# A change to a kernel

A Trainium2 kernel in Tile for eight cores. Each change is traced through the code before it is run; then its result is given, and at the end why.

## The inputs

From the reference program:

~~~python
D_MODEL = 1024
BATCH = 1
SEQ = 1024
DEPTH = 2
CHUNK = 64
NORM_EPS = 1e-6
A_HEAD_DIM = 64
A_WIDTH = D_MODEL // 2
A_HEADS = A_WIDTH // A_HEAD_DIM
A_DECAY_LORA = 64
A_ICLR_LORA = 64
A_VRES_LORA = 32
A_GATE_LORA = 128
A_GN_EPS = 64e-5
B_HEAD_DIM = 128
B_WIDTH = D_MODEL // 2
B_HEADS = B_WIDTH // B_HEAD_DIM
B_CONV = 4
EVEN_IN = 3 * A_WIDTH + 4 * B_WIDTH + 2 * B_HEADS
MIX_WIDTH = A_WIDTH + B_WIDTH
C_HEAD_DIM = 64
C_HEADS = D_MODEL // C_HEAD_DIM
C_WIDTH = C_HEADS * C_HEAD_DIM
C_WINDOW_CHUNKS = 8
C_MAX_REL = 256
D_FF = 4 * D_MODEL
PLE_DIM = 256
N_EVEN = (DEPTH + 1) // 2
N_ODD = DEPTH // 2
kernel_name = 'hybrid_rwkv7_gdn_chunkattn_trunk'
~~~

The reference program's inputs, by name, type and shape, before any split over the cores:

~~~text
x: bfloat16 [1, 1024, 1024]
p: bfloat16 [2, 1, 1024, 256]
norm_mix_g: bfloat16 [2, 1024]
norm_ffn_g: bfloat16 [2, 1024]
even_w_in: bfloat16 [1, 1024, 3592]
rwkv_mu_proj: bfloat16 [1, 3, 512]
rwkv_mu_lora: bfloat16 [1, 3, 1024]
rwkv_w0: bfloat16 [1, 512]
rwkv_w1: bfloat16 [1, 1024, 64]
rwkv_w2: bfloat16 [1, 64, 512]
rwkv_a0: bfloat16 [1, 512]
rwkv_a1: bfloat16 [1, 1024, 64]
rwkv_a2: bfloat16 [1, 64, 512]
rwkv_g1: bfloat16 [1, 1024, 128]
rwkv_g2: bfloat16 [1, 128, 512]
rwkv_k_k: bfloat16 [1, 512]
rwkv_k_a: bfloat16 [1, 512]
rwkv_r_k: bfloat16 [1, 8, 64]
rwkv_ln_g: bfloat16 [1, 512]
rwkv_ln_b: bfloat16 [1, 512]
rwkv_v_mu: bfloat16 [0, 1024]
rwkv_v0: bfloat16 [0, 512]
rwkv_v1: bfloat16 [0, 1024, 32]
rwkv_v2: bfloat16 [0, 32, 512]
gdn_conv_w: bfloat16 [1, 4, 1536]
gdn_a_log: bfloat16 [1, 4]
gdn_dt_bias: bfloat16 [1, 4]
gdn_norm_g: bfloat16 [1, 128]
even_w_out: bfloat16 [1, 1024, 1024]
attn_w_qkv: bfloat16 [1, 1024, 3072]
attn_q_g: bfloat16 [1, 64]
attn_k_g: bfloat16 [1, 64]
attn_rel_bias: bfloat16 [1, 16, 513]
attn_w_out: bfloat16 [1, 1024, 1024]
mlp_w1: bfloat16 [2, 1024, 4096]
mlp_w2: bfloat16 [2, 4096, 1024]
ple_w_proj: bfloat16 [2, 256, 1024]
ple_norm_g: bfloat16 [2, 1024]
ple_w_gate: bfloat16 [2, 1024, 1024]
~~~

## The kernel

This version passes the check below. Parts that the changes do not touch are left out, as marked.

~~~python
import math
import numpy as np
import concourse.bass as bass
from concourse import mybir
from concourse.kernels.custom_comms.operand import DstId, remote_transfer
from concourse.kernels.custom_comms.subchip_allgather import plan
from concourse.libnrt import PhysicalAddress, get_dma_mask_from_physical, logical_to_physical_core_id
AF = mybir.ActivationFunctionType
ALU = mybir.AluOpType
AX = mybir.AxisListType
BF = mybir.dt.bfloat16
FH = mybir.dt.float16
F32 = mybir.dt.float32
FR = mybir.dt.float32r
# ... lines 15 to 27 left out
        "rwkv_r_k": (None, MESH, None),
        "attn_rel_bias": (None, MESH, None),
    }
# ... lines 31 to 48 stand in the diff
    blk = same.astype(np.float32)
    h = np.concatenate([ident, le, lt, m1] + zms + [blk, lt, le, lt, le], 1).astype(np.float16)
    return f, h
class Emit:
    def __init__(self, tc, ins, outs):
        self.tc, self.nc, self.ins, self.outs = tc, tc.nc, ins, outs
    def dbg(self, name, ap):
# ... lines 56 to 62 left out
        nc.sync.dma_start(out=d[tuple(slice(None) for _ in shp)], in_=t[:])
    def pst(self, shape=(128, 512), dt=F32):
        if self.psx is not None:
            self.flip ^= 1
            if self.flip:
                return self.psx.tile(list(shape), dt, name="ps", tag="psx")
        return self.psp.tile(list(shape), dt, name="ps", tag="ps")
    def fill(self, ps, n, w=512):
        for _ in range(n):
            self.nc.tensor.matmul(ps[:, 0:w], self.id16, self.fillsrc[:, 0:w], start=True, stop=True)
# ... lines 73 to 91 left out
    def rms_rows(self, pool, x, gB, out, nm):
# ... lines 93 to 97 left out
        nc.vector.tensor_scalar(rs[:], ssq[:], 1.0 / 1024, 1e-6, op0=ALU.mult, op1=ALU.add)
        nc.gpsimd.tensor_tensor(rs[:], rs[:], self.mhalf[:, 0:1], op=ALU.pow)
        nc.vector.scalar_tensor_tensor(out, x, rs[:, 0:1], gB, op0=ALU.mult, op1=ALU.mult)
    def transpose8(self, src, dst):
        nc = self.nc
        ps = self.pst((128, 1024), FH)
        for k in range(8):
            nc.tensor.transpose(ps[:, k * 128:(k + 1) * 128], src[:, k * 128:(k + 1) * 128], self.id16)
        d = dst.rearrange("p k t -> p (k t)")
        nc.vector.tensor_copy(d[:, 0:512], ps[:, 0:512])
        nc.scalar.activation(d[:, 512:1024], ps[:, 512:1024], AF.Copy)
    def setup(self):
        nc, ins, cp = self.nc, self.ins, self.cp
# ... lines 111 to 113 left out
        cf = cp.tile([128, f.shape[1]], F32, name="cf")
        ch = cp.tile([128, h.shape[1]], FH, name="ch")
        self.pid = nc.partition_id()
# ... lines 117 to 128 stand in the diff
        self.mhalf = cp.tile([128, 64], F32, name="mhalf")
        nc.vector.memset(self.mhalf[:], -0.5)
        self.phalf = cp.tile([128, 8], F32, name="phalf")
        nc.vector.memset(self.phalf[:], 0.5)
        self.ones_bf = cp.tile([128, 128], BF, name="ones_bf")
# ... lines 134 to 141 stand in the diff
    def bcast_row(self, pool, src, n, nm, eng=None):
        t = pool.tile([128, n], BF, name=nm)
        (eng or self.nc.gpsimd).dma_start(out=t[:], in_=src.to_broadcast([128, n]))
        return t
    def load_a(self, pa):
# ... lines 147 to 162 left out
        with nc.allow_non_contiguous_dma("small"):
            nc.scalar.activation(self.bias[0:1, 0:1], self.bias[0:1, 0:1], AF.Copy)
# ... lines 165 to 210 left out
    def rel_bias(self, P):
        nc = self.nc
        self.bm = [self.cp.tile([128, 640], BF, name=f"bm{h}") for h in range(2)]
        for h in range(2):
            rb = self.rb[h]
            rv = P.tile([1, 768], BF, name=f"rv{h}")
            nc.gpsimd.tensor_copy(rv[:, 0:383], rb[:, 512:513].to_broadcast([1, 383]))
# ... lines 218 to 221 left out
            nc.sync.dma_start(out=sk[:, :], in_=sd[0:1, :].to_broadcast([128, 768]))
# ... lines 223 to 225 left out
    def fold(self, w, a, b, eng="v"):
        nc = self.nc
        w16 = w[:].bitcast(FH)
        for k in range(8):
            if eng[k % len(eng)] == "v":
                nc.vector.tensor_scalar(w16[:, k, a:b], w[:, k, a:b], self.g0[:, k:k + 1], None, op0=ALU.mult)
            else:
                nc.scalar.activation(w16[:, k, a:b], w[:, k, a:b], AF.Copy, scale=self.g32[:, k:k + 1])
    def front(self, pa, K, C, R):
        nc, tc, pid = self.nc, self.tc, self.pid
        B = self.B
        V, A, G = nc.vector, nc.scalar, nc.gpsimd
# ... lines 238 to 240 left out
        hT = self.hT = pa.tile([128, 8, 1026], FH, name="hT")
        self.load_a(pa)
# ... lines 243 to 251 stand in the diff
        xt = lambda c: self.xts[c // 2][:, c % 2, :]
        hns, pss = {}, {}
        def square(c):
            junk = pa.tile([128, 1024], BF, name="junk", tag="junk", bufs=1)
            A.activation(junk[:], xt(c), AF.Square, accum_out=ssq[:, c:c + 1])
        def rsq(c):
            V.tensor_scalar(rs[:, c:c + 1], ssq[:, c:c + 1], 1.0 / 1024, 1e-6, op0=ALU.mult, op1=ALU.add)
            G.tensor_tensor(rs[:, c:c + 1], rs[:, c:c + 1], self.mhalf[:, 0:1], op=ALU.pow)
# ... lines 260 to 262 left out
        def trans(c):
            ps = pss[c] = self.pst((128, 1024), FH)
            for k in range(8):
                nc.tensor.transpose(ps[:, k * 128:(k + 1) * 128], hns[c][:, k * 128:(k + 1) * 128], self.id16)
        def evac(c):
            V.tensor_copy(hT[:, :, 2 + c * 128:130 + c * 128], pss[c][:].rearrange("p (k t) -> p k t", k=8))
        def proj(w, off, n, hf, zt, pad):
# ... lines 270 to 272 left out
            return lambda: A.activation(zt[0:n, pad + hf * 512:pad + hf * 512 + 512], ps[0:n, :], AF.Copy)
# ... lines 274 to 295 left out
        g0b = g0[:].unsqueeze(1).to_broadcast([128, 3, 8])
        G.tensor_tensor(gmu[:], mul[:], g0b, op=ALU.mult)
        G.tensor_tensor(gmv[:], g0b, gmu[:], op=ALU.subtract)
        la, lb = [pa.tile([128, 2, 1024], BF, name="xt", tag="xt", bufs=4)[:].bitcast(FH).rearrange("p a (b c) -> p (a b) c", c=256) for _ in range(2)]
        for i, (a, b) in enumerate(((0, 64), (64, 128), (128, 256))):
            for dst, sc, eng in ((la, gmv, G), (lb, gmu, V)):
# ... lines 302 to 310 stand in the diff
        mf = pa.tile([128, 4], F32, name="mf")
        V.tensor_copy(mf[:, 0:2], self.mup[:])
        V.tensor_scalar(mf[:, 2:4], self.mup[:], -1.0, 1.0, op0=ALU.mult, op1=ALU.add)
        dm = pa.tile([128, 4, 128], FH, name="dm")
        for j in range(4):
            V.tensor_scalar(dm[:, j, :], self.id16, mf[:, j:j + 1], None, op0=ALU.mult)
# ... lines 317 to 336 left out
        A.activation(hm[0:64, 0:128], pl[0:64, 0:128], AF.Tanh)
        tg = pa.tile([128, 128], FH, name="tg")
        A.activation(tg[:], pl[:, 128:256], AF.Tanh, scale=0.5)
# ... lines 340 to 342 left out
        with tc.collective(replica_groups=ALL, shared_outs=[hid[:]], sems=1) as cc:
            (recv,) = cc.sems
            inc = cc.remote_dma_broadcast_einops(hid[:], hm[:], remote_sem=recv, repeat="R p f -> S p R f")
# ... lines 346 to 363 left out
        def sumsq(i, hf):
            sq = pa.tile([128, 512], BF, name="gsq", tag="gsq", bufs=2)
            V.tensor_tensor(sq[:], s[i][:, hf * 512:hf * 512 + 512], s[i][:, hf * 512:hf * 512 + 512], op=ALU.mult)
            def mm():
# ... lines 368 to 370 left out
                A.activation(ln[:, hf, :], ps[:], AF.Ln, scale=0.25, bias=self.bias[:, 0:1])
            return mm
        r, k, v = self.rk[:, :, 0:64], self.rk[:, :, 64:128], self.vg[:, :, 0:64]
        self.V = v
        self.gate = self.vg[:, :, 64:128]
        bc = lambda t: t[:].unsqueeze(1).to_broadcast([128, 8, 64])
        tt = lambda o, a, b, op: V.tensor_tensor(o, a, b, op=op)
        t1 = R.tile([128, 8, 64], FH, name="t1")
        tt(t1[:], k, bc(self.kkB), ALU.mult)
        sq = R.tile([128, 8, 64], F32, name="sq", tag="f2", bufs=2)
        A.activation(sq[:], t1[:], AF.Square)
        ev[0]()
        rn = R.tile([128, 8], F32, name="rn")
        V.tensor_reduce(rn[:], sq[:], axis=AX.X, op=ALU.add)
        V.tensor_scalar(rn[:], rn[:], 1e-6, None, op0=ALU.add)
        G.tensor_tensor(rn[:], rn[:], self.mhalf[:, 0:8], op=ALU.pow)
# ... lines 387 to 389 left out
        kah = R.tile([128, 64], F32, name="kah")
        V.tensor_scalar(kah[:], self.kaB[:], 0.5, None, op0=ALU.mult)
        kam = R.tile([128, 64], F32, name="kam")
# ... lines 393 to 401 stand in the diff
        for i in (1, 2):
            n = 64 if i == 2 else 128
            for t in range(4):
                V.tensor_scalar(dg[0:n, i * 4 + t, 0:n], self.id16[0:n, 0:n], cw32[0:n, i * 4 + t:i * 4 + t + 1], None, op0=ALU.mult)
        kk = R.tile([128, 8, 64], FH, name="kk")
        tt(kk[:], t1[:], rn[:].unsqueeze(2).to_broadcast([128, 8, 64]), ALU.mult)
# ... lines 408 to 412 left out
        for h in range(2):
            nc.tensor.matmul(psw[h][:], self.ones_bf[0:1, :], self.wa0[:].rearrange("p a b -> p (a b)"), start=True, stop=False, skip_group_check=True)
            for i in range(4):
                nc.tensor.matmul(psw[h][:, i * 128:(i + 1) * 128], hid[:, h * 4 + i, 0:128], self.wa2[:], start=False, stop=(i == 3), skip_group_check=True)
# ... lines 417 to 419 left out
        v3 = lambda ap: ap.rearrange("p (c j) -> p c j", c=8)
        sgw = R.tile([128, 8, 128], F32, name="sgw")
        for h in range(2):
            A.activation(sgw[:, h * 4:h * 4 + 4, :].rearrange("p c j -> p (c j)"), psw[h][:], AF.Tanh, scale=0.5)
        sg = R.tile([128, 8, 64], FR, name="sg")
        V.tensor_scalar(sg[:], sgw[:, :, 0:64], 0.5, 0.5, op0=ALU.mult, op1=ALU.add)
        tha = sgw[:, :, 64:128]
        ev = [proj(w16, 256, 66, 1, z[2], 3)]
# ... lines 428 to 437 stand in the diff
        tt(bb[:], kk[:], aa[:], ALU.mult)
        eG, eGn, eX, eS = [R.tile([128, 8, 64], F32, name=f"e{n}") for n in "GNXS"]
        A.activation(eX[:], v3(pe[1][:]), AF.Exp)
        A.activation(eGn[:], v3(pe[0][:]), AF.Exp, scale=-1.0)
        ba = B.tile([128, 8, 2], F32, name="ba")
        ps = self.pst()
        for c in range(8):
# ... lines 445 to 451 stand in the diff
        y = C.tile([128, 8], F32, name="gy")
        V.tensor_scalar(y[:], ba[:, :, 1], al32[:, 1:2], None, op0=ALU.add)
        ny = C.tile([128, 8], F32, name="gny")
        V.scalar_tensor_tensor(ny[:], y[:], -1.0, y[:], op0=ALU.mult, op1=ALU.min)
        A.activation(eG[:], v3(pe[0][:]), AF.Exp)
        be = self.be = K.tile([128, 8], F32, name="be")
        A.activation(be[:], ba[:, :, 0], AF.Tanh, scale=0.5)
        A.activation(ny[:], ny[:], AF.Exp)
        ea = C.tile([128, 1], F32, name="gea")
        A.activation(ea[:], al32[:, 0:1], AF.Exp)
        A.activation(eS[:], v3(pe[2][:]), AF.Exp)
        D = self.D = K.tile([64, 16], F32, name="D")
        A.activation(D[:], psd[0:64, 0:16], AF.Exp)
        At = R.tile([128, 8, 64], FR, name="At")
        V.scalar_tensor_tensor(At[:], kk[:], -1.0, eX[:], op0=ALU.mult, op1=ALU.mult)
        Bt = R.tile([128, 8, 64], FR, name="Bt")
        tt(Bt[:], bb[:], eGn[:], ALU.mult)
        t2 = R.tile([128, 8, 64], F32, name="t2", tag="f2", bufs=2)
        tt(t2[:], tha, bc(kah), ALU.mult)
        tt(t2[:], t2[:], bc(kam), ALU.add)
        k2 = self.k2 = R.tile([128, 8, 64], FH, name="k2")
        tt(k2[:], t2[:], k, ALU.mult)
        Kt = R.tile([128, 8, 64], FR, name="Kt")
        tt(Kt[:], k2[:], eGn[:], ALU.mult)
        Rt = R.tile([128, 8, 64], FR, name="Rt")
        tt(Rt[:], r, eG[:], ALU.mult)
        self.tgate = B.tile([128, 8, 64], FH, name="tgate")
        A.activation(self.tgate[:], self.gate, AF.Tanh, scale=0.5)
        R16 = self.R16 = K.tile([64, 8, 128], FH, name="R16")
        A4 = K.tile([128, 8, 4, 128], FH, name="A4")
        self.ATr, self.Arb, Aak, self.Ark = [A4[:, :, i, :] for i in range(4)]
        BTs, pps = {}, {}
        def inner_t(c):
            pps[c] = ps = self.pst()
            for i, sx in enumerate((Bt, Kt, At, Rt)):
                nc.tensor.matmul(ps[0:64, i * 128:(i + 1) * 128], sx[:, c, :], self.id32r[:], start=True, stop=True)
            BTs[c] = R.tile([64, 512], FR, name="BT", tag="BT", bufs=4)
            if c % 2 and c > 2:
                V.tensor_copy(BTs[c][:], ps[0:64, :])
            else:
                A.activation(BTs[c][:], ps[0:64, :], AF.Copy)
        def inner_m(c):
            BT = BTs[c]
            G.tensor_copy(R16[:, c, :], BT[:, 384:512].bitcast(F32))
            pm = self.pst()
            nc.tensor.matmul(pm[:, 0:256], BT[:, 0:128], BT[:, 256:512], start=True, stop=True)
            nc.tensor.matmul(pm[:, 256:512], BT[:, 128:256], BT[:, 256:512], start=True, stop=True)
            V.tensor_tensor(A4[:, c].rearrange("p a t -> p (a t)"), pm[:], self.mask4, op=ALU.mult)
        conv(2, 0)
        conv(2, 1)
        self.gg = B.tile([128, 8, 64], FH, name="gg")
        A.activation(self.gg[:], v3(psg[:]), AF.Copy)
# ... lines 504 to 506 left out
        A.activation(ny[:], ny[:], AF.Ln, bias=1.0)
# ... lines 508 to 511 left out
        V.tensor_scalar(be[:], be[:], 0.5, 0.5, op0=ALU.mult, op1=ALU.add)
        nbe = self.nbe = K.tile([128, 8], F32, name="nbe")
# ... lines 514 to 516 left out
        V.scalar_tensor_tensor(g[:], y[:], 0.0, ny[:], op0=ALU.max, op1=ALU.add)
# ... lines 518 to 525 left out
        def norm(i, hf):
            sl = slice(hf * 512, hf * 512 + 512)
            rr = pa.tile([128, 512], FH, name="thc", tag="thc", bufs=2)
            A.activation(rr[:], self.lns[1 - i][:, hf, :], AF.Exp, scale=-0.5, bias=self.bias[:, 1:2])
            V.tensor_tensor(qn[:, sl], s[i][:, sl], rr[:], op=ALU.mult)
# ... lines 531 to 542 left out
            cc.wait_inc(recv, 16, acquire=[qk[:]])
            cc.wait_inc(passed, inc, acquire=[qk[:]])
# ... lines 545 to 554 stand in the diff
            for i in range(4):
                Gs = C.tile([128, 128], FR, name="Gs", tag="Gs", bufs=4)
                V.tensor_scalar(Gs[:], self.gt32, g[:, h * 4 + i:h * 4 + i + 1], None, op0=ALU.mult)
                nc.tensor.matmul(psD[:, i * 128:i * 128 + 128], Gs[:], self.le32r[:], start=True, stop=True)
            A.activation(Dm[:, h * 4:h * 4 + 4, :].rearrange("p c t -> p (c t)"), psD[:], AF.Exp)
# ... lines 560 to 566 left out
        inner_t(7)
        inner_m(6)
# ... lines 569 to 584 stand in the diff
        for c in range(8):
            nc.tensor.matmul(ps[:, c * 64:(c + 1) * 64], Aak[:, c], v[:, c, :], start=True, stop=True)
        A.activation(XR[:, :, 64:128], ps[:].rearrange("p (c j) -> p c j", c=8), AF.Copy)
    def invert(self, C, AT, nm, act):
# ... lines 589 to 595 stand in the diff
        for c in range(8):
# ... lines 597 to 603 stand in the diff
            nc.gpsimd.memset(v4(Z, 1), 0.0)
            ps = self.pst()
            for c in range(8):
                nc.tensor.matmul(ps[:, c * 64:(c + 1) * 64], AT[:, c, :], v4(T, 0)[:, c], start=True, stop=True)
# ... lines 608 to 614 stand in the diff
                    nc.tensor.matmul(pb[:, sl], TT[:, c, :], v4(Z, 0)[:, c], start=True, stop=False)
                    nc.tensor.matmul(pb[:, sl], self.id16, v4(T, 0)[:, c], start=False, stop=True)
                nc.scalar.activation(v4(T, 0), pv(pb), AF.Copy)
                yield None
            pa = self.pst()
            for c in range(8):
                sl = slice(c * 64, (c + 1) * 64)
                nc.tensor.matmul(pa[:, sl], Z[:, c, :], v4(TT, 1)[:, c], start=True, stop=not act)
                if act:
                    nc.tensor.matmul(pa[:, sl], self.id16, v4(TT, 1)[:, c], start=False, stop=True)
            if act:
                nc.scalar.activation(v4(TT, 1), pv(pa), AF.Copy)
            else:
                nc.vector.tensor_tensor(v4(TT, 1), v4(TT, 1), pv(pa), op=ALU.add)
            yield None
        yield TT
    def rwkv_mid(self, C, TT):
        nc = self.nc
        self.WU = WU = C.tile([128, 8, 128], FH, name="WU")
        for h in range(2):
            ps = self.pst()
            for c in range(4):
# ... lines 637 to 686 stand in the diff
        out = iter(())
        H = self.H
        ps = self.rwkv_prep(0)
# ... lines 690 to 706 stand in the diff
            for _ in range(2):
                next(out, None)
# ... lines 709 to 712 left out
    def post_prep(self, C):
        nc = self.nc
        B = self.B
        bc = lambda t: t[:].unsqueeze(1).to_broadcast([128, 8, 64])
# ... lines 717 to 720 left out
        nc.vector.tensor_reduce(bs[:], bon[:], axis=AX.X, op=ALU.add)
# ... lines 722 to 725 left out
        nc.gpsimd.tensor_tensor(bv[:], self.V, bs[:].unsqueeze(2).to_broadcast([128, 8, 64]), op=ALU.mult)
        self.SG = sg = B.tile([128, 8, 64], F32, name="sgate")
        nc.vector.scalar_tensor_tensor(sg[:], self.tgate[:], 1.0, self.gate, op0=ALU.add, op1=ALU.mult)
# ... lines 729 to 731 left out
        nc.gpsimd.tensor_tensor(bv[:], bv[:], bc(self.lnbB), op=ALU.add)
# ... lines 733 to 735 left out
        nc.gpsimd.tensor_tensor(sg[:], sg[:], bc(ng), op=ALU.mult)
        yield
    def rwkv_out(self, C, h, dst):
        nc = self.nc
        cs = slice(h * 4, h * 4 + 4)
# ... lines 741 to 758 left out
        nc.vector.tensor_tensor(dst[:, cs, :], self.Y[:, cs, :], self.BV[:, cs, :], op=ALU.add)
        yield
    def gdn_pre(self, K, C):
        nc = self.nc
        qT, kT = self.qT, self.kT
        self.ATg = ATg = K.tile([128, 8, 128], FH, name="ATg")
        self.qkT = qkT = K.tile([128, 8, 128], FH, name="qkT")
        pk = [self.pst(), self.pst()]
        for c in range(8):
            t = slice(c * 128, (c + 1) * 128)
# ... lines 769 to 772 left out
    def gdn_rows(self, K, C):
        nc = self.nc
        qT, kT, E, Kd, Dm, qkT = self.qT, self.kT, self.gE, self.Kd, self.Dm, self.qkT
        p3 = lambda p, n: p[:, 0:8 * n].rearrange("p (c j) -> p c j", c=8)
        b3 = lambda a, n: a.unsqueeze(2).to_broadcast([128, 8, n])
        self.XG = XG = K.tile([128, 8, 192], FH, name="XG")
        Kr = C.tile([128, 8, 128], FH, name="Kr")
        pk = self.pst((128, 1024), FH)
        for c in range(8):
            t = slice(c * 128, (c + 1) * 128)
            nc.tensor.transpose(pk[:, t], kT[:, t], self.id16)
        nc.scalar.activation(Kr[:].rearrange("p c t -> p (c t)"), pk[:], AF.Copy)
        yield
        Eq = C.tile([128, 8], F32, name="Eq")
        nc.vector.tensor_scalar(Eq[:], E[:, 0:8], 128 ** -0.5, None, op0=ALU.mult)
# ... lines 788 to 796 stand in the diff
            nc.tensor.transpose(pv[:, c * 64:(c + 1) * 64], self.s2[:, c * 128:(c + 1) * 128], self.id16[0:64, 0:64])
        nc.scalar.activation(XG[:, :, 0:64], p3(pv, 64), AF.Copy, scale=0.5)
        yield
        pq = self.pst((128, 1024), FH)
        self.Qd = Qd = K.tile([128, 8, 128], FH, name="Qd")
        for c in range(8):
            t = slice(c * 128, (c + 1) * 128)
            nc.tensor.transpose(pq[:, t], qT[:, t], self.id16)
        for c in range(8):
            nc.scalar.activation(Qd[:, c, :], pq[:, c * 128:(c + 1) * 128], AF.Copy, scale=Eq[:, c:c + 1])
        yield
        nc.vector.tensor_tensor(Dm[:], Dm[:], self.le16.unsqueeze(1).to_broadcast([128, 8, 128]), op=ALU.mult)
        for h in range(2):
            p = self.pst()
            for i in range(4):
                t = slice((h * 4 + i) * 128, (h * 4 + i + 1) * 128)
# ... lines 813 to 822 stand in the diff
        for h in range(4):
            ps = self.pst()
# ... lines 825 to 827 left out
            if h % 2:
                for i in range(2):
                    c = h * 2 + i
                    nc.scalar.activation(UW[:, c, :], ps[:, i * 192:(i + 1) * 192], AF.Copy, scale=self.be[:, c:c + 1])
# ... lines 832 to 891 stand in the diff
        S, UW = self.S, self.UW
        ps = self.gdn_prep(0)
# ... lines 894 to 909 stand in the diff
                self.fill(self.pst(), 1, 256)
            yield
    def rows_T(self, P, src, n, hT, ident, dt, nm):
        nc = self.nc
        ps = self.pst((128, 512), dt)
        for k in range(4):
            nc.tensor.transpose(ps[:, k * 128:(k + 1) * 128], src[:, k * 128:(k + 1) * 128], ident)
        nc.scalar.activation(hT[:, n * 4:n * 4 + 4, :].rearrange("p k t -> p (k t)"), ps[:], AF.Copy)
    def mix_ffn(self, P, F, xr, yT, y_mid, wo, gT, w1, w2, wg, pn, spare, out, gap):
        nc = self.nc
        V, A = nc.vector, nc.scalar
        sl = [slice(n * 512, (n + 1) * 512) for n in range(2)]
# ... lines 922 to 927 left out
        po = [self.pst(), self.pst()]
        for h in range(2):
            for n in range(2):
                for k in range(h * 4, h * 4 + 4):
                    nc.tensor.matmul(po[n][:], yT[:, k, :], wo[:, k, sl[n]], start=(k == 0), stop=(k == 7), skip_group_check=True)
# ... lines 933 to 935 left out
        for n in range(2):
            V.tensor_tensor(xb[:, sl[n]], xr[:, sl[n]], po[n][:], op=ALU.add)
# ... lines 938 to 973 left out
        po = [self.pst(), self.pst()]
# ... lines 975 to 1007 left out
    def ple_load(self, i):
        nc, ins = self.nc, self.ins
        P = self.pp
# ... lines 1011 to 1017 left out
    def ple_T(self, lds):
        nc = self.nc
        P = self.pp
# ... lines 1021 to 1054 left out
    def attn_load(self):
        nc, ins, pid, cp, P = self.nc, self.ins, self.pid, self.lp, self.pp
# ... lines 1057 to 1067 left out
    def attn_weights(self):
        nc, cp, P = self.nc, self.lp, self.pp
# ... lines 1070 to 1074 left out
    def attention(self, P, hall, sall, dst):
        nc = self.nc
        with self.tc.manual_schedule(engines={ET.PE, ET.Activation, ET.DVE}):
# ... lines 1078 to 1084 left out
            rr = [P.tile([128, 1024], F32, name=f"arr{i}") for i in range(2)]
# ... lines 1086 to 1138 left out
        for b in range(8):
# ... lines 1140 to 1142 left out
            for h in range(2):
# ... lines 1144 to 1160 left out
                po = self.pst()
# ... lines 1162 to 1166 left out
    def run(self):
# ... lines 1168 to 1170 left out
        with ExitStack() as st:
# ... lines 1172 to 1178 left out
            with ExitStack() as sL, ExitStack() as sx:
                self.psx = sx.enter_context(tc.psum_pool(name="psx", bufs=4))
                self.B = B = sL.enter_context(tc.sbuf_pool(name="B", bufs=1))
                K = sL.enter_context(tc.sbuf_pool(name="K", bufs=1))
# ... lines 1183 to 1193 left out
                C = sL.enter_context(tc.sbuf_pool(name="C", bufs=1, reuse_waits="tile"))
# ... lines 1195 to 1248 left out
            with tc.collective(replica_groups=ALL, shared_outs=[a2r[:]], sems=1) as cc:
                (recv,) = cc.sems
                u16 = mybir.dt.uint16
                inc = cc.remote_dma_broadcast_einops(a2r[:].bitcast(u16), a2a[:].bitcast(u16), remote_sem=recv, rearrange="R p S f -> S p R f")
                cc.wait_inc(recv, inc, acquire=[a2r[:]])
            with tc.sbuf_pool(name="wst2", bufs=4, reuse_waits="tile") as wB, tc.sbuf_pool(name="P", bufs=1, reuse_waits="tile") as P, tc.psum_pool(name="psa", bufs=2, reuse_waits="tile") as self.psa:
# ... lines 1255 to 1308 left out
                with tc.sbuf_pool(name="At", bufs=1, reuse_waits="tile") as A:
                    hall = [A.tile([128, 8, 4, 128], FH, name=f"hall{i}") for i in range(2)]
                    sall = A.tile([128, 8, 2], F32, name="sall")
                    with tc.collective(replica_groups=ALL, shared_outs=[t[:] for t in hall] + [sall[:]], sems=3) as cc:
                        inc = []
                        for n in range(2):
                            inc.append(cc.remote_dma_broadcast_einops(hall[n][:].rearrange("p r k t -> p r (k t)"), hmine[:, n * 4:n * 4 + 4, :].rearrange("p k t -> p (k t)"), remote_sem=cc.sems[n], repeat="R p f -> S p R f"))
                        nc.gpsimd.tensor_tensor(mine[:, 0:1], mine[:, 1:2], self.mhalf[:, 0:1], op=ALU.pow)
                        inc.append(cc.remote_dma_broadcast_einops(sall[:], mine[:], remote_sem=cc.sems[2], repeat="R p f -> S p R f"))
# ... lines 1318 to 1327 left out
                    with tc.collective(replica_groups=ALL, shared_outs=[orc[:]], sems=1) as cc:
                        (recv,) = cc.sems
                        inc = cc.remote_dma_broadcast_einops(orc[:], oat[:], remote_sem=recv, rearrange="R p S f -> S p R f")
# ... lines 1331 to 1363 left out
        ps = self.pst((128, 1024), FH)
# ... lines 1365 to 1387 left out
~~~

## The check

Each version is built for the chip and then run in the instruction-level simulator with its race detector on. The run must end, and the outputs must be finite and agree with the reference within bounds. A version can fail by a data race, a semaphore race, a deadlock, NaN or inf, wrong values, a read of memory that it has not written, or a refusal by the build. The simulator fills memory that was never written with NaN and refuses most reads of bytes that still belong to an earlier tile. Tile gives a tile its slot at its first write; tiles of one tag take their slots in the order in which the code first writes them, while other ready work may be reordered; a deadlock over slots is found when the kernel is built. The race detector takes semaphore waits and drains, with what follows from them, as order. Queue order serves between TensorE's matmuls and transposes, except in the row-tile case below; on another engine it does not order a compute instruction's write after an earlier compute instruction's read, whatever the distance. It also counts as data races, when nothing orders them, two engines on one PSUM bank and 32-partition quadrant, reads included; two matmuls from different row tiles of one tiling mode into one bank and quadrant; and two Pool instructions in which different Q7 cores both read or both write the same 16 partitions, the cores being counted from each operand's start partition. A wait on an engine's compute instruction covers its earlier compute instructions. Most reads of SBUF or PSUM bytes last written under another tensor's name are refused, padding included.

## Change 1, to the kernel above

~~~diff
--- before.py
+++ after.py
@@ -31,18 +31,18 @@
 def consts():
     t = np.arange(128)
     same = (t[:, None] // 64) == (t[None, :] // 64)
-    le = ((t[:, None] <= t[None, :]) & same).astype(np.float32)
-    lt = ((t[:, None] < t[None, :]) & same).astype(np.float32)
-    gt = ((t[:, None] > t[None, :]) & same).astype(np.float32)
+    le = (t[:, None] <= t[None, :]).astype(np.float32)
+    lt = (t[:, None] < t[None, :]).astype(np.float32)
+    gt = (t[:, None] > t[None, :]).astype(np.float32)
     c = -math.exp(-0.5)
-    oe = np.repeat((t < 64).astype(np.float32)[:, None], 128, 1)
-    oo = 1.0 - oe
-    co = np.stack([c * (t < 64), c * (t >= 64)], 1).astype(np.float32)
-    f = np.concatenate([le, gt, c * le, c * lt, c * gt, oe, oo, co, np.zeros((128, 2), np.float32)], 1).astype(np.float32)
+    first = np.repeat((t < 64).astype(np.float32)[:, None], 128, 1)
+    z = np.zeros(128)
+    co = np.stack([c * (t >= 64), z, c * (t < 64), z], 1).astype(np.float32)
+    f = np.concatenate([le, gt, c * (le - first), c * (lt - first), c * gt, c * first, np.ones((128, 128)), co], 1).astype(np.float32)
     ident = np.eye(128, dtype=np.float32)
     m1 = ((t[:, None] // 2 == t[None, :] // 2) & (t[:, None] < t[None, :])).astype(np.float32)
     zms = []
-    for b in (2, 4, 8, 16, 32):
+    for b in (2, 4, 8, 16, 32, 64):
         nb = 128 // (2 * b)
         cols = np.repeat(np.arange(nb), b)
         zms.append(((t[:, None] // (2 * b) == cols[None, :]) & ((t % (2 * b)) >= b)[:, None]).astype(np.float32))
@@ -117,12 +117,12 @@
         nc.sync.dma_start(out=ch[:, 0:128], in_=hd[:, 0:128])
         self.late_consts = [(ch[:, 128:], hd[:, 128:]), (cf[:], fd[:, :])]
         s = lambda i: cf[:, i * 128:(i + 1) * 128]
-        self.le32, self.gt32, self.cle, self.clt, self.cgt, self.oe, self.oo = [s(i) for i in range(7)]
-        self.co2 = cf[:, 7 * 128:7 * 128 + 2]
+        self.le32, self.gt32, self.cle, self.clt, self.cgt, self.cfi, self.one32 = [s(i) for i in range(7)]
+        self.co4 = cf[:, 7 * 128:7 * 128 + 4]
         self.id16 = ch[:, 0:128]
         self.le16, self.lt16, self.m1 = ch[:, 128:256], ch[:, 256:384], ch[:, 384:512]
-        self.zm = [ch[:, 512 + i * 64:576 + i * 64] for i in range(5)]
-        o = 512 + 320
+        self.zm = [ch[:, 512 + i * 64:576 + i * 64] for i in range(6)]
+        o = 512 + 384
         self.fillsrc = ch[:, o + 128:o + 640]
         self.blk16 = ch[:, o:o + 128]
         self.mask4 = ch[:, o + 128:o + 640]
@@ -134,8 +134,8 @@
         nc.vector.memset(self.ones_bf[:], 1.0)
         self.id32r = cp.tile([128, 128], FR, name="id32r")
         self.le32r = cp.tile([128, 128], FR, name="le32r")
-        self.cr = [cp.tile([128, 128], FR, name=f"cr{i}") for i in range(3)]
-        self.co2r = cp.tile([128, 2], FR, name="co2r")
+        self.cr = [cp.tile([128, 128], FR, name=f"cr{i}") for i in range(4)]
+        self.co4r = cp.tile([128, 4], FR, name="co4r")
         self.bias = cp.tile([128, 4], F32, name="biasc")
         for i, v in enumerate((1e-6, math.log(0.5), math.log(0.5 * 128 ** -0.5), math.log(0.125))):
             nc.vector.memset(self.bias[:, i:i + 1], v)
@@ -243,9 +243,9 @@
         G.memset(hT[:, :, 0:2], 0.0)
         for t, n in ((z[1], 3), (z[2], 3), (z3, 1), (z4, 1)):
             G.memset(t[:, 0:n], 0.0)
-        Bb = self.Bb = K.tile([128, 8, 2, 64], FH, name="Bb")
-        Kb = self.Kb = K.tile([128, 8, 2, 64], FH, name="Kb")
-        self.Kd = K.tile([128, 8, 2, 128], FH, name="Kd")
+        Bb = self.Bb = K.tile([128, 8, 64], FH, name="Bb")
+        Kb = self.Kb = K.tile([128, 8, 64], FH, name="Kb")
+        self.Kd = K.tile([128, 8, 128], FH, name="Kd")
         ssq = pa.tile([128, 8], F32, name="ssq")
         rs = pa.tile([128, 8], F32, name="rs")
         w16, wB16 = self.wA[:].bitcast(FH), self.wB[:].bitcast(FH)
@@ -302,9 +302,6 @@
                 eng.tensor_tensor(dst[:, :, a:b], lw[:, :, a:b], sc[:, i, :].unsqueeze(2).to_broadcast([128, 8, b - a]), op=ALU.mult)
         ho = pa.tile([128, 8, 130], FH, name="ho")
         G.tensor_copy(ho[:], hT[:, :, bass.ds(pid * 128, 130)])
-        for d in (Bb, Kb, self.Kd):
-            for e in range(2):
-                G.memset(d[64 - e * 64:128 - e * 64, :, e, :], 0.0)
         ev[0]()
         ev[1]()
         ev = [proj(wB16, 0, 128, 1, z3, 1), proj(wB16, 128, 128, 1, z4, 1)]
@@ -393,9 +390,9 @@
         V.tensor_scalar(kam[:], self.kaB[:], -0.5, 1.0, op0=ALU.mult, op1=ALU.add)
         V.tensor_copy(self.le32r[:], self.le32)
         V.tensor_copy(self.id32r[:], self.id16)
-        for d, m in zip(self.cr, (self.cle, self.clt, self.cgt)):
+        for d, m in zip(self.cr, (self.cle, self.clt, self.cgt, self.cfi)):
             V.tensor_copy(d[:], m)
-        V.tensor_copy(self.co2r[:], self.co2)
+        V.tensor_copy(self.co4r[:], self.co4)
         dg = pa.tile([128, 12, 128], FH, name="dg")
         cw32 = pa.tile([128, 12], F32, name="cw32")
         V.tensor_copy(cw32[:], self.cw[:].rearrange("p a b -> p (a b)"))
@@ -428,10 +425,11 @@
         ev[0]()
         sgf = sg[:].rearrange("p c j -> p (c j)")
         pe = []
-        for lhs in self.cr:
+        for i, lhs in enumerate(self.cr[:3]):
             ps = self.pst()
-            nc.tensor.matmul(ps[:], lhs[:], sgf, start=True, stop=True)
+            nc.tensor.matmul(ps[:], lhs[:], sgf, start=True, stop=(i < 2), skip_group_check=(i == 2))
             pe.append(ps)
+        nc.tensor.matmul(pe[2][:, 0:448], self.cr[3][:], sgf[:, 64:512], start=False, stop=True, skip_group_check=True)
         aa = R.tile([128, 8, 64], FH, name="aa")
         V.tensor_scalar(aa[:], tha, 0.5, 0.5, op0=ALU.mult, op1=ALU.add)
         bb = self.bb = R.tile([128, 8, 64], FH, name="bb")
@@ -445,7 +443,9 @@
             nc.tensor.matmul(ps[:, c * 2:c * 2 + 2], z[2][0:66, 3 + c * 128:131 + c * 128], self.id16[0:66, 64:66], start=True, stop=True)
         psd = self.pst()
         for c in range(8):
-            nc.tensor.matmul(psd[0:64, c * 2:c * 2 + 2], sg[:, c, :], self.co2r[:], start=True, stop=True)
+            nc.tensor.matmul(psd[0:64, c * 2:c * 2 + 2], sg[:, c, :], self.co4r[:, 0:2], start=True, stop=(c == 7))
+            if c < 7:
+                nc.tensor.matmul(psd[0:64, c * 2:c * 2 + 2], sg[:, c + 1, :], self.co4r[:, 2:4], start=False, stop=True)
         V.tensor_copy(ba[:].rearrange("p c j -> p (c j)"), ps[:, 0:16])
         al32 = C.tile([128, 2], F32, name="al32")
         V.tensor_copy(al32[:], self.al[:])
@@ -545,10 +545,10 @@
         inner_m(2)
         inner_t(4)
         psE = self.pst()
-        for i, m in enumerate((self.le32, self.gt32, self.oe, self.oo)):
+        for i, m in enumerate((self.le32, self.gt32, self.one32)):
             nc.tensor.matmul(psE[:, i * 8:(i + 1) * 8], m, g[:], start=True, stop=True)
-        E = self.gE = K.tile([128, 32], F32, name="gE")
-        A.activation(E[:], psE[:, 0:32], AF.Exp)
+        E = self.gE = K.tile([128, 24], F32, name="gE")
+        A.activation(E[:], psE[:, 0:24], AF.Exp)
         Dm = self.Dm = C.tile([128, 8, 128], FH, name="Dm")
         def decay(h):
             psD = self.pst()
@@ -569,16 +569,12 @@
         inner_m(7)
         self.Ds = C.tile([128, 8, 128], FH, name="Ds")
         V.tensor_tensor(self.Ds[:], Dm[:], self.lt16.unsqueeze(1).to_broadcast([128, 8, 128]), op=ALU.mult)
-        for e in range(2):
-            rr = slice(e * 64, e * 64 + 64)
-            G.tensor_tensor(Bb[rr, :, e, :], bb[rr], eS[rr], op=ALU.mult)
-        for e in range(2):
-            rr = slice(e * 64, e * 64 + 64)
-            G.tensor_tensor(Kb[rr, :, e, :], k2[rr], eS[rr], op=ALU.mult)
+        G.tensor_tensor(Bb[:], bb[:], eS[:], op=ALU.mult)
+        G.tensor_tensor(Kb[:], k2[:], eS[:], op=ALU.mult)
         self.XR = XR = K.tile([128, 8, 128], FH, name="XR")
         G.tensor_copy(XR[:, :, 0:64], At[:].bitcast(F32))
-        self.diagD = K.tile([64, 16, 64], F32, name="diagD")
-        G.tensor_tensor(self.diagD[:], self.id16[0:64, 0:64].unsqueeze(1).to_broadcast([64, 16, 64]), D[:].unsqueeze(2).to_broadcast([64, 16, 64]), op=ALU.mult)
+        self.diagD = K.tile([64, 8, 64], F32, name="diagD")
+        G.tensor_tensor(self.diagD[:], self.id16[0:64, 0:64].unsqueeze(1).to_broadcast([64, 8, 64]), D[:, ::2].unsqueeze(2).to_broadcast([64, 8, 64]), op=ALU.mult)
         bon = self.bon = B.tile([128, 8, 64], FH, name="bon")
         G.tensor_tensor(bon[:], r, k2[:], op=ALU.mult)
         ps = self.pst()
@@ -589,7 +585,7 @@
         nc = self.nc
         o = 0 if nm == "r" else 4
         TT, T, z0, z1 = [C[:, o + i, :].rearrange("p (c t) -> p c t", t=128) for i in range(4)]
-        zs = [z0, z1, z0, z1, z0]
+        zs = [z0, z1, z0, z1, z0, z1]
         nc.vector.tensor_tensor(TT, AT, self.m1.unsqueeze(1).to_broadcast([128, 8, 128]), op=ALU.mult)
         nc.vector.tensor_tensor(TT, TT, self.id16.unsqueeze(1).to_broadcast([128, 8, 128]), op=ALU.add)
         ps = self.pst((128, 1024), FH)
@@ -597,7 +593,7 @@
             nc.tensor.transpose(ps[:, c * 128:(c + 1) * 128], TT[:, c, :], self.id16)
         nc.scalar.activation(T.rearrange("p c t -> p (c t)"), ps[:], AF.Copy)
         yield None
-        for i, b in enumerate((2, 4, 8, 16, 32)):
+        for i, b in enumerate((2, 4, 8, 16, 32, 64)):
             nb = 128 // (2 * b)
             Z = zs[i]
             v4 = lambda t, h: t.rearrange("p c (n two b) -> p c n two b", two=2, b=b)[:, :, :, h, :]
@@ -608,7 +604,7 @@
             pv = lambda p: p[:].rearrange("p (c n b) -> p c n b", c=8, b=b)
             nc.vector.tensor_tensor(v4(Z, 0), pv(ps), self.zm[i].rearrange("p (n b) -> p n b", b=b).unsqueeze(1).to_broadcast([128, 8, nb, b]), op=ALU.mult)
             yield None
-            if b < 32:
+            if b < 64:
                 pb = self.pst()
                 for c in range(8):
                     sl = slice(c * 64, (c + 1) * 64)
@@ -637,50 +633,30 @@
                 nc.tensor.matmul(ps[:, c * 128:(c + 1) * 128], TT[:, h * 4 + c, :], self.XR[:, h * 4 + c, :], start=True, stop=True)
             nc.scalar.activation(WU[:, h * 4:h * 4 + 4, :].rearrange("p c t -> p (c t)"), ps[:], AF.Copy)
             yield
-        self.MM = MM = C.tile([64, 16, 64], FH, name="MMr")
+        self.MM = MM = C.tile([64, 8, 64], FH, name="MMr")
         self.QT = QT = C.tile([64, 8, 128], FH, name="QTr")
-        self.b0 = b0 = C.tile([64, 8, 64], FH, name="b0r")
-        self.MQ = MQ = C.tile([64, 8, 128], FH, name="MQr")
         self.H = C.tile([64, 8, 64], FH, name="H")
         self.Y = C.tile([128, 8, 64], FH, name="Y")
         self.junk = C.tile([128, 64], BF, name="junkc")
         self.Ysum = C.tile([128, 8], F32, name="Ysum")
         self.Ysq = C.tile([128, 8], F32, name="Ysq")
+        ps = self.pst()
+        for c in range(8):
+            nc.tensor.matmul(ps[0:64, c * 64:(c + 1) * 64], WU[:, c, 0:64], self.Bb[:, c, :], start=True, stop=True)
+        nc.vector.tensor_tensor(MM[:], self.diagD[:], ps[0:64, :].rearrange("p (c j) -> p c j", c=8), op=ALU.add)
         for h in range(2):
             cs = slice(h * 4, h * 4 + 4)
             ps = self.pst()
             for i in range(4):
                 c = h * 4 + i
-                nc.tensor.matmul(ps[0:64, i * 128:i * 128 + 64], self.Bb[:, c, 0, :], WU[:, c, 0:64], start=True, stop=True)
-                nc.tensor.matmul(ps[0:64, i * 128 + 64:i * 128 + 128], WU[:, c, 0:64], self.Bb[:, c, 1, :], start=True, stop=True)
-            nc.vector.tensor_tensor(MM[:, h * 8:h * 8 + 8, :], self.diagD[:, h * 8:h * 8 + 8, :], ps[0:64, :].rearrange("p (c j) -> p c j", c=8), op=ALU.add)
-            ps = self.pst()
-            for i in range(4):
-                c = h * 4 + i
                 nc.tensor.matmul(ps[0:64, i * 128:(i + 1) * 128], WU[:, c, 0:64], self.Arb[:, c, :], start=True, stop=True)
             nc.vector.tensor_tensor(QT[:, cs, :], self.R16[:, cs, :], ps[0:64, :].rearrange("p (c j) -> p c j", c=4), op=ALU.add)
-            ps = self.pst()
-            for i in range(4):
-                c = h * 4 + i
-                nc.tensor.matmul(ps[0:64, i * 64:(i + 1) * 64], self.Bb[:, c, 0, :], WU[:, c, 64:128], start=True, stop=False)
-                nc.tensor.matmul(ps[0:64, i * 64:(i + 1) * 64], self.Kb[:, c, 0, :], self.V[:, c, :], start=False, stop=True)
-            nc.scalar.activation(b0[:, cs, :].rearrange("p c j -> p (c j)"), ps[0:64, 0:256], AF.Copy)
             yield
-        for h in range(2):
-            ps = self.pst()
-            for i in range(4):
-                c = h * 4 + i
-                nc.tensor.matmul(ps[0:64, i * 128:i * 128 + 64], MM[:, 2 * c, :], MM[:, 2 * c + 1, :], start=True, stop=True)
-                nc.tensor.matmul(ps[0:64, i * 128 + 64:i * 128 + 128], MM[:, 2 * c, :], QT[:, c, 64:128], start=True, stop=True)
-            nc.scalar.activation(MQ[:, h * 4:h * 4 + 4, :].rearrange("p c j -> p (c j)"), ps[0:64, :], AF.Copy)
-            if h == 0:
-                yield
     def rwkv_prep(self, c):
         nc = self.nc
         ps = self.pst()[0:64, 0:64]
-        nc.tensor.matmul(ps, self.Bb[:, c, 1, :], self.WU[:, c, 64:128], start=True, stop=False)
-        nc.tensor.matmul(ps, self.Kb[:, c, 1, :], self.V[:, c, :], start=False, stop=False)
-        nc.tensor.matmul(ps, self.MM[:, 2 * c + 1, :], self.b0[:, c, :], start=False, stop=(c == 0))
+        nc.tensor.matmul(ps, self.Bb[:, c, :], self.WU[:, c, 64:128], start=True, stop=False)
+        nc.tensor.matmul(ps, self.Kb[:, c, :], self.V[:, c, :], start=False, stop=(c == 0))
         return ps
     def rwkv_steps(self, C, dst):
         nc = self.nc
@@ -690,17 +666,15 @@
         for c in range(8):
             if c < 7:
                 if c:
-                    nc.tensor.matmul(ps, self.MQ[:, c, 0:64], H[:, c, :], start=False, stop=True)
+                    nc.tensor.matmul(ps, self.MM[:, c, :], H[:, c, :], start=False, stop=True)
                 nc.vector.tensor_copy(H[:, c + 1, :], ps)
                 if c < 6:
                     ps = self.rwkv_prep(c + 1)
             py = self.psc.tile([128, 64], F32, name="py", tag="py", bufs=2)
             nc.tensor.matmul(py[:], self.Arb[:, c, :], self.WU[:, c, 64:128], start=True, stop=False, skip_group_check=True)
-            nc.tensor.matmul(py[:], self.Ark[:, c, :], self.V[:, c, :], start=False, stop=False, skip_group_check=True)
+            nc.tensor.matmul(py[:], self.Ark[:, c, :], self.V[:, c, :], start=False, stop=(c == 0), skip_group_check=True)
             if c:
-                nc.tensor.matmul(py[0:64, :], self.QT[:, c, 0:64], H[:, c, :], start=False, stop=False, skip_group_check=True)
-                nc.tensor.matmul(py[64:128, :], self.MQ[:, c, 64:128], H[:, c, :], start=False, stop=False, skip_group_check=True)
-            nc.tensor.matmul(py[64:128, :], self.QT[:, c, 64:128], self.b0[:, c, :], start=False, stop=True, skip_group_check=True)
+                nc.tensor.matmul(py[:], self.QT[:, c, :], H[:, c, :], start=False, stop=True, skip_group_check=True)
             nc.scalar.activation(self.Y[:, c, :], py[:], AF.Copy, accum_out=self.Ysum[:, c:c + 1])
             nc.scalar.activation(self.junk[:], py[:], AF.Square, accum_out=self.Ysq[:, c:c + 1])
             yield
@@ -788,9 +762,7 @@
         nE = C.tile([128, 8], F32, name="nE")
         nc.vector.tensor_scalar(nE[:], E[:, 0:8], -1.0, None, op0=ALU.mult)
         nc.vector.tensor_tensor(XG[:, :, 64:192], p3(pk, 128), b3(nE[:], 128), op=ALU.mult)
-        for e in range(2):
-            rr = slice(e * 64, e * 64 + 64)
-            nc.gpsimd.tensor_tensor(Kd[rr, :, e, :], Kr[rr], b3(E[:, 8:16], 128)[rr], op=ALU.mult)
+        nc.gpsimd.tensor_tensor(Kd[:], Kr[:], b3(E[:, 8:16], 128), op=ALU.mult)
         yield
         pv = self.pst((128, 1024), FH)
         for c in range(8):
@@ -813,10 +785,9 @@
                 nc.tensor.matmul(p[:, i * 128:(i + 1) * 128], kT[:, t], qT[:, t], start=True, stop=True)
             nc.vector.scalar_tensor_tensor(qkT[:, h * 4:h * 4 + 4, :].rearrange("p c t -> p (c t)"), p[:], 128 ** -0.5, Dm[:, h * 4:h * 4 + 4, :].rearrange("p c t -> p (c t)"), op0=ALU.mult, op1=ALU.mult)
             yield
-        self.dG = dG = K.tile([128, 16, 128], FH, name="dG")
-        for e in range(2):
-            nc.gpsimd.tensor_tensor(dG[:].rearrange("p (c e) t -> p c e t", e=2)[:, :, e, :], self.id16.unsqueeze(1).to_broadcast([128, 8, 128]), b3(E[:, 16 + e * 8:24 + e * 8], 128), op=ALU.mult)
-            yield
+        self.dG = dG = K.tile([128, 8, 128], FH, name="dG")
+        nc.gpsimd.tensor_tensor(dG[:], self.id16.unsqueeze(1).to_broadcast([128, 8, 128]), b3(E[:, 16:24], 128), op=ALU.mult)
+        yield
     def gdn_mid(self, C, TT):
         nc = self.nc
         self.UW = UW = C.tile([128, 8, 192], FH, name="UW")
@@ -832,60 +803,28 @@
                 yield
             else:
                 nc.vector.tensor_tensor(UW[:, h * 2:h * 2 + 2, :], ps[:, 0:384].rearrange("p (c j) -> p c j", c=2), self.be[:, h * 2:h * 2 + 2].unsqueeze(2).to_broadcast([128, 2, 192]), op=ALU.mult)
-        self.MMg = MM = C.tile([128, 16, 128], FH, name="MMg")
+        self.MMg = MM = C.tile([128, 8, 128], FH, name="MMg")
         self.QTg = QT = C.tile([128, 8, 128], FH, name="QTg")
-        self.b0g = b0 = C.tile([128, 8, 64], FH, name="b0g")
-        self.MPg = MP = C.tile([128, 8, 128], FH, name="MPg")
-        self.QPg = QP = C.tile([128, 8, 64], FH, name="QPg")
         self.S = C.tile([128, 8, 64], FH, name="S")
-        for h in range(4):
-            ps = self.pst()
-            for i in range(4):
-                c, e = divmod(h * 4 + i, 2)
-                l, r = self.Kd[:, c, e, :], UW[:, c, 64:192]
-                if e:
-                    l, r = r, l
-                nc.tensor.matmul(ps[:, i * 128:(i + 1) * 128], l, r, start=True, stop=False)
-                nc.tensor.matmul(ps[:, i * 128:(i + 1) * 128], self.id16, self.dG[:, h * 4 + i, :], start=False, stop=True)
-            o = MM[:, h * 4:h * 4 + 4, :].rearrange("p c t -> p (c t)")
-            if h % 2:
-                nc.vector.tensor_copy(o, ps[:])
-            else:
-                nc.scalar.activation(o, ps[:], AF.Copy)
-            if h % 2 == 0:
-                q = h // 2
-                cs = slice(q * 4, q * 4 + 4)
-                ps = self.pst()
-                for i in range(4):
-                    c = q * 4 + i
-                    nc.tensor.matmul(ps[:, i * 128:(i + 1) * 128], self.Qd[:, c, :], self.id16, start=True, stop=False)
-                    nc.tensor.matmul(ps[:, i * 128:(i + 1) * 128], UW[:, c, 64:192], self.qkT[:, c, :], start=False, stop=True)
-                nc.scalar.activation(QT[:, cs, :].rearrange("p c t -> p (c t)"), ps[:], AF.Copy)
-                ps = self.pst()
-                for i in range(4):
-                    c = q * 4 + i
-                    nc.tensor.matmul(ps[:, i * 64:(i + 1) * 64], self.Kd[:, c, 0, :], UW[:, c, 0:64], start=True, stop=True)
-                nc.vector.tensor_copy(b0[:, cs, :].rearrange("p c t -> p (c t)"), ps[:, 0:256])
-            yield
         for q in range(2):
             cs = slice(q * 4, q * 4 + 4)
             ps = self.pst()
             for i in range(4):
                 c = q * 4 + i
-                nc.tensor.matmul(ps[:, i * 128:(i + 1) * 128], MM[:, 2 * c, :], MM[:, 2 * c + 1, :], start=True, stop=True)
-            nc.vector.tensor_copy(MP[:, cs, :].rearrange("p c t -> p (c t)"), ps[:])
+                nc.tensor.matmul(ps[:, i * 128:(i + 1) * 128], UW[:, c, 64:192], self.Kd[:, c, :], start=True, stop=False)
+                nc.tensor.matmul(ps[:, i * 128:(i + 1) * 128], self.id16, self.dG[:, c, :], start=False, stop=True)
+            nc.vector.tensor_copy(MM[:, cs, :].rearrange("p c t -> p (c t)"), ps[:])
             ps = self.pst()
             for i in range(4):
                 c = q * 4 + i
-                nc.tensor.matmul(ps[:, i * 64:(i + 1) * 64], MM[:, 2 * c, :], QT[:, c, 64:128], start=True, stop=True)
-            nc.scalar.activation(QP[:, cs, :].rearrange("p c t -> p (c t)"), ps[:, 0:256], AF.Copy)
-            if q == 0:
-                yield
+                nc.tensor.matmul(ps[:, i * 128:(i + 1) * 128], self.Qd[:, c, :], self.id16, start=True, stop=False)
+                nc.tensor.matmul(ps[:, i * 128:(i + 1) * 128], UW[:, c, 64:192], self.qkT[:, c, :], start=False, stop=True)
+            nc.scalar.activation(QT[:, cs, :].rearrange("p c t -> p (c t)"), ps[:], AF.Copy)
+            yield
     def gdn_prep(self, c):
         nc = self.nc
         ps = self.pst()[:, 0:64]
-        nc.tensor.matmul(ps, self.Kd[:, c, 1, :], self.UW[:, c, 0:64], start=True, stop=False)
-        nc.tensor.matmul(ps, self.MMg[:, 2 * c + 1, :], self.b0g[:, c, :], start=False, stop=(c == 0))
+        nc.tensor.matmul(ps, self.Kd[:, c, :], self.UW[:, c, 0:64], start=True, stop=(c == 0))
         return ps
     def gdn_steps(self):
         nc = self.nc
@@ -894,16 +833,14 @@
         for c in range(8):
             if c < 7:
                 if c:
-                    nc.tensor.matmul(ps, self.MPg[:, c, :], S[:, c, :], start=False, stop=True)
+                    nc.tensor.matmul(ps, self.MMg[:, c, :], S[:, c, :], start=False, stop=True)
                 nc.vector.tensor_copy(S[:, c + 1, :], ps)
                 if c < 6:
                     ps = self.gdn_prep(c + 1)
             po = self.psc.tile([128, 64], F32, name="po", tag="po", bufs=2)
-            nc.tensor.matmul(po[:], self.qkT[:, c, :], UW[:, c, 0:64], start=True, stop=False, skip_group_check=True)
+            nc.tensor.matmul(po[:], self.qkT[:, c, :], UW[:, c, 0:64], start=True, stop=(c == 0), skip_group_check=True)
             if c:
-                nc.tensor.matmul(po[0:64, :], self.QTg[:, c, 0:64], S[:, c, :], start=False, stop=False, skip_group_check=True)
-                nc.tensor.matmul(po[64:128, :], self.QPg[:, c, :], S[:, c, :], start=False, stop=False, skip_group_check=True)
-            nc.tensor.matmul(po[64:128, :], self.QTg[:, c, 64:128], self.b0g[:, c, :], start=False, stop=True, skip_group_check=True)
+                nc.tensor.matmul(po[:], self.QTg[:, c, :], S[:, c, :], start=False, stop=True, skip_group_check=True)
             nc.vector.tensor_tensor(self.dst_g[:, c, :], po[:], self.SG[:, c, :], op=ALU.mult)
             nc.scalar.activation(self.junk[:], po[:], AF.Square, accum_out=self.ossq[:, c:c + 1])
             if c >= 4:
~~~

### Trace

1. Hunks in order.
- `consts`: le, lt, gt lose the 64-block; `first`, `co` (4 columns) and a sixth zm for b=64 arrive.
- `setup`: slices renamed, `o = 512 + 384`, four `cr` tiles, `co4r` [128,4].
- `front`: Bb, Kb, Kd lose their parity axis and their memsets; pe[2] gains a second matmul; psd gains accumulation; E becomes [128,24]; Bb, Kb and diagD are written whole.
- `invert`: a sixth level, b=64.
- `rwkv_mid`, `rwkv_prep`, `rwkv_steps`: eight 128-token steps from MM and QT; b0 and MQ go.
- `gdn_rows`, `gdn_mid`, `gdn_prep`, `gdn_steps`: the same; dG and MMg have 8 blocks; b0g, MPg, QPg go.

2. Constant offsets. f is seven 128-wide blocks plus 4 columns, 900 in all, as before (two plus two padding). The order le, gt, three decays, c·first, ones matches the seven names, and `co4` takes 896:900. h is 512 + 6·64 = 896, then blk at 896:1024 and four masks at 1024:1536. With o = 896, `blk16` is 896:1024 and `mask4` is 1024:1536. Both tiles take their width from `f.shape[1]` and `h.shape[1]`. Every slice lands on its block.

3. What do the decay matrices now compute? For column t, `le - first` sums s in 64..t when t ≥ 64, and minus s in t+1..63 when t < 64. So eG, eX and eGn are relative to the middle of the chunk. R and A then need a state decayed to that middle. pe[2] starts with c·gt over all 512 columns and adds `self.cr[3]` times `sgf[:, 64:512]` into `pe[2][:, 0:448]`: chunk c receives the first-half sum of chunk c+1. eS therefore carries each token to the middle of the next chunk. Chunk 7 gets no addition, but its Bb and Kb feed no used state.

4. PSUM bits for pe[2]: the first matmul starts the bank and sets all 512 columns, and the second has start=False, so by the Trainium skill's PSUM page it adds on 0:448. No `pst` call intervenes, and Exp into eS reads later through Tile's dependency.

5. psd: for c=0, start=True clears the bank's bits and writes columns 0:2; then `sg[:, 1, :]` with `co4r[:, 2:4]`, start=False, adds to 0:2. Trip c=1 clears bits again, but columns 0:2 are finished and their data stay. Trip 7 has no second matmul and stop=True. Even columns hold c·(second half of c + first half of c+1), odd ones 0. D = Exp, all 16 columns written; `D[:, ::2]` gives 8 columns, matching [64,8,64]. That decay carries middle to middle, agreeing with step 3.

6. First reads after the memsets went. `G.tensor_tensor(Bb[:], bb[:], eS[:])` writes all of [128,8,64], likewise Kb; `Kd[:]` is written whole from Kr. The memsets filled halves that no longer exist, so nothing unwritten is read. The new Pool operands start at partition 0, so each core serves the same partitions in all of them; no cross-core overlap is added.

7. GDN decay: psD is Gsᵀ·le, the sum of g over i < s ≤ t, now across the full 128; le16 and lt16 mask the rest. E columns 0:8, 8:16 and 16:24 are prefix, suffix and total, and the printed readers use exactly those ranges.

8. Inversion, b=64: nb = 1, so v4 views [128,8,1,2,64] and splits halves. zm[5] is 64 columns with ones for t ≥ 64. Each ps uses 8·64 = 512 columns, one bank. z1 is reused at i=5; `v4(Z, 1)` is memset and `v4(Z, 0)` written, so all of Z is fresh. b=32 now updates T because 32 < 64, which level 64 reads; at b=64 only TT's second half changes, the last product required. Levels 2..64 cover 128.

9. RWKV recurrence. MM[c] = diagD + WᵀBb, used as lhsT, so it gives (diag + BbᵀW)H. Trip 0: prep(0) has stop=True, H[1] is written, prep(1) opens. Trip 3: MM[3]·H[3] is added, H[4] written. Trip 6: H[7] is written and no prep opens. Trip 7 only reads H[7]. H[0] is read nowhere, since `if c` guards it. py closes at c=0 with Ark, otherwise with QT over all 128 partitions; there is no open group left. The GDN trips run the same way with Kd, MMg and S; po closes at c=0 on qkT.

10. GDN blocks: each 128-column block does start=True then start=False before the next block starts, so a cleared bit never hits an unfinished sum. The `UW` slice as lhsT and `Kd` as rhs give MM transposed correctly for the step. dG is K.tile [128,8,128], written whole.

11. Range: does the centring overflow? eX and eG could previously not exceed 1. At t=0 they are now exp(0.607·Σ of 64 sigmoids), at most e^38.8 ≈ 7e16. In FR tiles that fits, and masked products reach about e^77.6 ≈ 5e33, finite before the zero mask multiplies. But `G.tensor_copy(XR[:, :, 0:64], At[:].bitcast(F32))` and `G.tensor_copy(R16[:, c, :], ...)` store into fp16, limit 65504. A normalised kk entry near 1/8 needs the sum to pass about 13, a mean sigmoid near 0.34 over 64 tokens. With decays below that, such entries stay in range; with sigmoids centred at 0.5 they reach e^19 and become inf, then NaN in the matmuls. The decay bias `wa0` and its draw are not printed, so this is a real hazard that the lines neither close nor force.

12. Generator yields: invert yields two more times, rwkv_mid, gdn_rows and gdn_mid fewer. The driver in `run` is left out; it cannot be judged here. Names b0, MQ, oe, oo and co2 appear in no printed remaining reader.

13. Space: Bb, Kb, Kd, dG, MMg, MMr and diagD halve, and six tiles go; additions are one 512-byte cr row, 8 bytes of co4r and 128 of ch. There is no pressure.

14. Weighing: algebra, indices, accumulation bits and first writes all hold. The one open hazard is fp16 overflow of centred At and R16, which would show as inf or NaN, and it depends on unprinted decay values; slow decays, sigmoids well under a third, would keep it harmless. The riskiest new access is the second accumulation into `pe[2][:, 0:448]`, closed by start=False after a matmul that set every column. The forecast leans to a pass, with non-finite values the main alternative.

Verdict before the run: it passes the check (chance of passing: 60 in 100).

### Result

The version produced NaN or inf.

~~~text
concourse.bass_interp.WorkerFailure: Worker process crashed during simulation: 1 (exit code 1), 2 (exit code 1), 3 (exit code 1), 4 (exit code 1), 5 (exit code 1), 6 (exit code 1), 7 (exit code 1), 8 (exit code 1)
Worker 1 raised bass_rust.NonfiniteError: XR_1442 has 134 nonfinite elements, 0.81787109375%
(The other workers' errors are in this exception's `raised`, and on stderr.)
~~~

## Trying a fix

Step 11 found it: 134 of 16,384 elements is 0.8179 percent, one 128 by 128 chunk of `XR`, which takes centred `At` in fp16. `XR` and `R16` need start-relative decay, with `eS` ending at the chunk and `D` spanning it; the fp32 score operands stay centred.

~~~diff
--- before.py
+++ after.py
@@ -38,5 +38,5 @@
     first = np.repeat((t < 64).astype(np.float32)[:, None], 128, 1)
     z = np.zeros(128)
-    co = np.stack([c * (t >= 64), z, c * (t < 64), z], 1).astype(np.float32)
+    co = np.stack([z + c, c * (t < 64), z, z], 1).astype(np.float32)
     f = np.concatenate([le, gt, c * (le - first), c * (lt - first), c * gt, c * first, np.ones((128, 128)), co], 1).astype(np.float32)
     ident = np.eye(128, dtype=np.float32)
@@ -426,9 +426,8 @@
         sgf = sg[:].rearrange("p c j -> p (c j)")
         pe = []
-        for i, lhs in enumerate(self.cr[:3]):
+        for lhs in self.cr[:3]:
             ps = self.pst()
-            nc.tensor.matmul(ps[:], lhs[:], sgf, start=True, stop=(i < 2), skip_group_check=(i == 2))
+            nc.tensor.matmul(ps[:], lhs[:], sgf, start=True, stop=True)
             pe.append(ps)
-        nc.tensor.matmul(pe[2][:, 0:448], self.cr[3][:], sgf[:, 64:512], start=False, stop=True, skip_group_check=True)
         aa = R.tile([128, 8, 64], FH, name="aa")
         V.tensor_scalar(aa[:], tha, 0.5, 0.5, op0=ALU.mult, op1=ALU.add)
@@ -437,4 +436,7 @@
         eG, eGn, eX, eS = [R.tile([128, 8, 64], F32, name=f"e{n}") for n in "GNXS"]
         A.activation(eX[:], v3(pe[1][:]), AF.Exp)
+        nc.tensor.matmul(pe[1][:], self.cr[3][:], sgf, start=True, stop=True)
+        eF = R.tile([128, 8, 64], F32, name="eF")
+        A.activation(eF[:], v3(pe[1][:]), AF.Exp)
         A.activation(eGn[:], v3(pe[0][:]), AF.Exp, scale=-1.0)
         ba = B.tile([128, 8, 2], F32, name="ba")
@@ -444,7 +446,5 @@
         psd = self.pst()
         for c in range(8):
-            nc.tensor.matmul(psd[0:64, c * 2:c * 2 + 2], sg[:, c, :], self.co4r[:, 0:2], start=True, stop=(c == 7))
-            if c < 7:
-                nc.tensor.matmul(psd[0:64, c * 2:c * 2 + 2], sg[:, c + 1, :], self.co4r[:, 2:4], start=False, stop=True)
+            nc.tensor.matmul(psd[0:64, c * 2:c * 2 + 2], sg[:, c, :], self.co4r[:, 0:2], start=True, stop=True)
         V.tensor_copy(ba[:].rearrange("p c j -> p (c j)"), ps[:, 0:16])
         al32 = C.tile([128, 2], F32, name="al32")
@@ -493,5 +493,5 @@
         def inner_m(c):
             BT = BTs[c]
-            G.tensor_copy(R16[:, c, :], BT[:, 384:512].bitcast(F32))
+            G.tensor_tensor(R16[:, c, :], BT[:, 384:512].bitcast(F32), D[:, 2 * c + 1:2 * c + 2].to_broadcast([64, 128]), op=ALU.mult)
             pm = self.pst()
             nc.tensor.matmul(pm[:, 0:256], BT[:, 0:128], BT[:, 256:512], start=True, stop=True)
@@ -573,5 +573,5 @@
         G.tensor_tensor(Kb[:], k2[:], eS[:], op=ALU.mult)
         self.XR = XR = K.tile([128, 8, 128], FH, name="XR")
-        G.tensor_copy(XR[:, :, 0:64], At[:].bitcast(F32))
+        G.tensor_tensor(XR[:, :, 0:64], At[:].bitcast(F32), eF[:], op=ALU.mult)
         self.diagD = K.tile([64, 8, 64], F32, name="diagD")
         G.tensor_tensor(self.diagD[:], self.id16[0:64, 0:64].unsqueeze(1).to_broadcast([64, 8, 64]), D[:, ::2].unsqueeze(2).to_broadcast([64, 8, 64]), op=ALU.mult)
~~~

The factors in `eF` and the odd columns of `D` cancel the centring before the fp16 writes, so both stored decays are at most one. The recurrence then runs start to start, and the scores do not depend on the reference point. `eF` costs 2 KiB per partition against about 8 KiB freed in pool K, and `pe[1]` stays live slightly longer. Schedule, slots and the accuracy of 128-token inversion in fp16 remain risks; passing is likelier. Chance of passing: 73 in 100.

The patched version passed the check.

The run bears out the repair: with `eF` and the odd columns of `D` in place no non-finite value appears and the outputs agree; the patched version was not run on a chip. It cures the fault and keeps the eight 128-token steps, giving up only the middle-to-middle carry. The new matmul into `pe[1]` must wait for the `eX` read. No run tested the `R16` hunk alone.

## Why change 1 failed

The rule is the code's arithmetic against fp16's range: a float32r value may be as large as the centring makes it, an fp16 copy of it may not. The kernel before the change had the same copy, protected by `c * lt` under `same`, whose exponents are at most 0.

On a chip the same values exceed fp16. Inf and a clamp would both be wrong, and chunks 1 to 6 carry W into the state. The failing version was not run there.

The trace in hindsight. Step 11 found the place and the arithmetic, then left it open as neither closed nor forced, and step 14 leant to a pass by supposing "slow decays, sigmoids well under a third". Nothing printed supports that. A sigmoid centred at 0.5 gives an exponent of 19.4, well past the 13 or so at which a kk entry of 1/8 overflows, so an unclosed bound should have weighed against the pass.

The second narrowing, of Rt through `R16`, carries a like hazard at up to 63 terms; step 11 gives `eG` 64 terms at t=0, but `le` keeps s = 0 and leaves 63. The patched version removes it with the odd columns of `D`. Whether it overflowed no run shows.

Smaller errors: step 12 gives `invert` two more yields, but a level adds three, one after Z, one after T now that b=32 takes that branch, and one at the end. Step 13 says six tiles go; five do: `b0r`, `MQr`, `b0g`, `MPg`, `QPg`.

To carry over. When a change re-centres a decay so that exponents can turn positive, bound each exponential over the whole span, and compare the bound of every value that it feeds into an fp16 store, other factors included, with 65504. A bound that rests on unprinted input values is not closed.
